# A change to a kernel

A Trainium2 kernel in raw Bass. Each change is traced through the code before it is run; then its result is given, and at the end why.

## The inputs

From the reference program:

~~~python
D_MODEL = 1024
BATCH = 1
SEQ = 512
DEPTH = 1
HEAD_DIM = 64
FOX_HEADS = 6
FOX_WIDTH = FOX_HEADS * HEAD_DIM
POOL_GROUPS = 4
POOL_GROUP_DIM = 64
POOL_WINDOWS = (2, 4, 8, 16)
POOL_WIDTH = POOL_GROUPS * POOL_GROUP_DIM
NSA_HEADS = 6
NSA_KV_HEADS = 2
NSA_REP = NSA_HEADS // NSA_KV_HEADS
NSA_WIDTH = NSA_HEADS * HEAD_DIM
KV_WIDTH = NSA_KV_HEADS * HEAD_DIM
N_BRANCH = 3
CMP_LEN = 32
CMP_STRIDE = 16
CMP_HIDDEN = 256
SEL_BLOCK = 64
SEL_TOPN = 16
WINDOW = 512
FORCE_SCORE = 1.0e4
Q_BLOCK = 128
MIX_WIDTH = FOX_WIDTH + POOL_WIDTH + NSA_WIDTH
IN_SPLITS = (FOX_WIDTH, FOX_WIDTH, FOX_WIDTH, FOX_HEADS, POOL_WIDTH, NSA_WIDTH,
             KV_WIDTH, KV_WIDTH, KV_WIDTH, KV_WIDTH, KV_WIDTH, KV_WIDTH, NSA_HEADS * N_BRANCH)
IN_WIDTH = 3 * FOX_WIDTH + FOX_HEADS + POOL_WIDTH + NSA_WIDTH + 6 * KV_WIDTH + NSA_HEADS * N_BRANCH
MEM_LEN = 256
MEM_HEADS = 4
MEM_HEAD_DIM = D_MODEL // MEM_HEADS
N_GROUPS = 4
EXPERTS_PER_GROUP = 4
FINE_TOP_K = 2
EXPERT_FF = 512
~~~

The reference program's inputs, by name, type and shape:

~~~text
x: float32 [1, 512, 1024]
mem: float32 [1, 256, 1024]
mix_norm_g: float32 [1, 1024]
w_in: float32 [1, 1024, 2584]
fox_forget_b: float32 [1, 6]
pool_w: float32 [1, 4, 64, 64]
pool_scale: float32 [1, 256]
cmp_pe_k: float32 [1, 32, 64]
cmp_pe_v: float32 [1, 32, 64]
cmp_w1_k: float32 [1, 2048, 256]
cmp_w2_k: float32 [1, 256, 64]
cmp_w1_v: float32 [1, 2048, 256]
cmp_w2_v: float32 [1, 256, 64]
nsa_gate_b: float32 [1, 18]
w_out: float32 [1, 1024, 1024]
xattn_norm_g: float32 [1, 1024]
mem_norm_g: float32 [1, 1024]
xattn_wq: float32 [1, 1024, 1024]
xattn_wk: float32 [1, 1024, 1024]
xattn_wv: float32 [1, 1024, 1024]
xattn_wo: float32 [1, 1024, 1024]
ffn_norm_g: float32 [1, 1024]
router_coarse_w: float32 [1, 1024, 4]
router_coarse_b: float32 [1, 4]
router_fine_w: float32 [1, 1024, 16]
router_fine_b: float32 [1, 16]
exp_w_gate: float32 [1, 16, 1024, 512]
exp_w_up: float32 [1, 16, 1024, 512]
exp_w_down: float32 [1, 16, 512, 1024]
final_norm_g: float32 [1024]
~~~

## The kernel

This version passes the check below. Parts that the changes do not touch are left out, as marked.

~~~python
import concourse.bass as bass
from concourse import mybir
from contextlib import ExitStack
F32 = mybir.dt.float32
F32R = mybir.dt.float32r
BF16 = mybir.dt.bfloat16
I32 = mybir.dt.int32
ALU = mybir.AluOpType
ACT = mybir.ActivationFunctionType
AX = mybir.AxisListType
P = 128
D = 1024
KD = D // P
T = 512
NT = T // P
DH = 64
FOX_H = 6
NSA_H = 6
NSA_G = 2
NSA_R = NSA_H // NSA_G
FOX_W = FOX_H * DH
POOL_W = 256
POOL_WINDOWS = (2, 4, 8, 16)
NSA_W = NSA_H * DH
KV_W = NSA_G * DH
SMALL_W = FOX_H + 3 * NSA_H
CMP_LEN, CMP_STRIDE = 32, 16
N_CMP = T // CMP_STRIDE - 1
CMP_PAD = 32
CMP_HID = 256
MEM = 256
MT = MEM // P
MEM_H = 4
NEXP = 16
NGRP = 4
PER = 4
FF = 512
KF = FF // P
EPS = 1e-6
ROUT_W = NGRP + NEXP
PIECE = 2048
RAW = 3
CPART = 1024
SPLIT = 2
MRAW, MSPLIT = 6, 3
RING = 2 * MRAW
DRING = 4
CHUNK = 96
N_CONST, N_CONST2, N_ROWS = 6, 12, 7
PARTS = 3
LAST_ROW = 64 + 2 * PARTS
MAXCH = NEXP + (2 * T) // CHUNK + 1
NLIST = MAXCH + 1
def offsets():
    names = ["fq", "fk", "fv", "ff", "pool", "nq", "kcm", "vcm", "ksl", "vsl", "kwn", "vwn", "gate"]
    widths = [FOX_W, FOX_W, FOX_W, FOX_H, POOL_W, NSA_W] + [KV_W] * 6 + [3 * NSA_H]
    at, out = 0, {}
    for n, w in zip(names, widths):
        out[n] = at
        at += w
    return out
def build(nc, A, C, out):
    O = offsets()
    with ExitStack() as ctx:
        def sb(name, shape, dt=F32):
            return ctx.enter_context(nc.sbuf_tensor(name, shape, dt))
        def sem(name):
            return ctx.enter_context(nc.semaphore(name))
        def dram(name, shape, dt=F32):
            return nc.dram_tensor(name, shape, dt, kind="Internal").ap()
# ... lines 71 to 73 left out
        with nc.sbuf_tensor("ahi", [P, KD, T], F32R) as ahi, nc.sbuf_tensor("alo", [P, KD, T], F32R) as alo:
            pass
        s2_hi = sb("s2_hi", [P, PIECE], F32R)
        s2_lo = sb("s2_lo", [P, PIECE], F32R)
        raw_a = sb("raw_a", [P, 2, PIECE])
        mhi = sb("mhi", [P, KD * MEM], F32R)
        mlo = sb("mlo", [P, KD * MEM], F32R)
        with nc.sbuf_tensor("arena_r", [P, 15040], F32R) as arena_r:
            pass
        arena = sb("arena", [P, 15040])
        with nc.sbuf_tensor("cw_hi", [P, CPART], F32R) as cw_hi, nc.sbuf_tensor("cw_lo", [P, CPART], F32R) as cw_lo:
            pass
        gbc = sb("gbc", [P, D])
        tok = sb("tok", [P, 4, D])
# ... lines 88 to 110 left out
        KcB = sb("KcB", [P, NSA_G, CMP_PAD], F32R)
# ... lines 112 to 124 left out
        ps = [ctx.enter_context(nc.psum_tensor(f"ps{i}", [P, 512], F32)) for i in range(8)]
        h3d = dram("h3d", [T + P, D])
        xod = dram("xod", [T + P, D])
        def carve(at, *shape):
            n = 1
            for s in shape:
                n *= s
            ap = arena[:, at:at + n]
            if len(shape) == 1:
                return ap, at + n
            names = "abc"[:len(shape)]
            spec = f"p ({' '.join(names)}) -> p {' '.join(names)}"
            return ap.rearrange(spec, **{k: s for k, s in zip(names, shape)}), at + n
        Qf, at = carve(0, FOX_H, T)
        Kf, at = carve(at, FOX_H, T)
        fox_end = at
        at += (NSA_H + 2 * NSA_G) * T
        Vf, at = carve(at, NT, FOX_W)
        vs_at = at
        Vs, at = carve(at, NT, KV_W)
        Vw, at = carve(at, NT, KV_W)
        Fb, _ = carve(vs_at, 16, NSA_G, N_CMP)
        Vc, at = carve(at, NSA_G, NSA_R * DH)
        Pc, at = carve(at, NT, NSA_H, CMP_PAD)
        assert at <= 15040
        X, at = carve(0, NT, D)
        QTx, at = carve(at, KD, T)
        KTm, at = carve(at, KD, MEM)
        Vm, at = carve(at, MT, D)
        assert at <= 15040
        raw_x, at = carve(NT * D, MRAW - RAW, PIECE)
        assert at <= NT * D + KD * (T + MEM)
        H3, at = carve(NT * D + KD * (T + MEM), NT, D)
        assert at <= 15040
        first_hot = work[:, 2096:2096 + NT * CHUNK].rearrange("p (t s) -> p t s", t=NT)
        raw_r, _ = carve(0, 2, PIECE)
        raw_h, _ = carve(NT * D + KD * (T + MEM), 2, PIECE)
        sum_bank = (2, 6, 4, 0)
        grid = tok[0:CHUNK, 3, 0:6 * CHUNK].rearrange("s (q j) -> s q j", q=6)
        KG = [tok[:, 2 + b, :].rearrange("p (g t) -> p g t", g=NSA_G) for b in range(2)]
        Pr = [work[:, 512 * b:512 * b + 512] for b in range(3)] + [tok[:, b, 0:512] for b in range(2)]
        PTr = [work[:, 1536 + 512 * b:2048 + 512 * b] for b in range(2)] \
            + [tok[:, b, 512 * c:512 * c + 512] for b, c in ((0, 1), (1, 1), (2, 0), (2, 1))]
        PTc = [[tok[0:NSA_R * CMP_PAD, 3, 512 + 256 * b + P * g:512 + 256 * b + P * (g + 1)] for g in range(NSA_G)]
               for b in range(2)]
        tri = work[:, 0:T]
# ... lines 171 to 176 left out
        rT = work[0:2 * ROUT_W, 2080:2080 + T]
        UW = T + 16
        bf_stage = work[:, 640:640 + 5 * P]
        cumr = work[0:FOX_H, 1600:1600 + 2 * T].rearrange("p (b t) -> p b t", b=2)
        Ub, Sa, Sb = (work[:, UW * b:UW * (b + 1)] for b in range(3))
        pooled = work[:, 3 * UW:3 * UW + 2 * T].rearrange("p (f t) -> p f t", f=2)
        identb, maskb, maskc, sut, ones = (bfc[:, P * b:P * (b + 1)] for b in range(5))
        invw, corr, pscale = pcon[:, :, 0:1], pcon[:, :, 1:17], pscale_t[:, :].unsqueeze(2)
        NB = NSA_G * N_CMP
        by_t = "p (h t) -> p h t"
        QA = arena_r[:, fox_end:fox_end + NSA_H * T].rearrange(by_t, t=T)
        KA = {b: arena_r[:, c:c + NSA_G * T].rearrange(by_t, t=T)
              for b, c in (("s", fox_end + NSA_H * T), ("w", fox_end + (NSA_H + NSA_G) * T))}
        KB = {"s": mlo[:, NSA_G * T:2 * NSA_G * T].rearrange(by_t, t=T), "w": cw_hi[:, :].rearrange(by_t, t=T)}
        qb = [m[:, 0:n * T].rearrange(by_t, t=T) for m, n in ((mhi, 4), (mlo, 2))]
        def QB(h):
            return qb[h // 4][:, h % 4, :]
        blk = [m[:, :].rearrange("p (j m) -> p j m", j=16) for m in (mhi, mlo)]
        gsum = work[0:NB, 512:1024].rearrange("p (k n) -> p k n", k=2)
        memhi = mhi[:, :].rearrange("p (k t) -> p k t", k=KD)
        memlo = mlo[:, :].rearrange("p (k t) -> p k t", k=KD)
        xghi = mhi[:, 0:KD * CHUNK].rearrange("p (k t) -> p k t", k=KD)
        xglo = mlo[:, 0:KD * CHUNK].rearrange("p (k t) -> p k t", k=KD)
        hehi = mhi[:, KD * CHUNK:KD * CHUNK + KF * CHUNK].rearrange("p (k t) -> p k t", k=KF)
        helo = mlo[:, KD * CHUNK:KD * CHUNK + KF * CHUNK].rearrange("p (k t) -> p k t", k=KF)
        sg, he = work[0:CHUNK, 0:FF], work[0:CHUNK, FF:2 * FF]
        at, cut = 0, []
        for w in (MAXCH, 4, NEXP, NT, NLIST + 1, 1, CHUNK):
            cut.append(tabs[:, at:at + w])
            at += w
        hgrid, tiew, eiota, tokid, cgrid, dummy, siota = cut
        def cols(w, c0, n):
            return w[:, c0:c0 + n].rearrange("(k p) n -> p k n", p=P)
# ... lines 210 to 213 left out
        KEY = {}
        def piece(key, loads, grps):
            KEY[key] = len(pieces)
            for kind, idx, c0, n, eng in grps:
                groups.append((len(pieces), kind, idx, c0, n, eng))
            pieces.append(loads)
        def two(key, w, c0, eng="act"):
            piece(key, [(0, cols(w, c0, 256))], [("F", f, f * P, P, eng) for f in range(2)])
        def pair(key, w, c0, c1, *eng):
            piece(key, [(0, cols(w, c0, P)), (P, cols(w, c1, P))],
                  [("F", f, f * P, P, eng[f] if eng else "act") for f in range(2)])
# ... lines 225 to 235 left out
        HALVED = {("nq0", 0): 1, ("nq0", 1): 2, ("nq1", 0): 3, ("nq1", 1): 4, ("win", 0): 5}
        NPART = 8
        cmp_w = [A[f"cmp_w1_{c}"][0].rearrange("(i j p) n -> i p j n", j=4, p=P) for c in "kv"]
        part_after = {(key, f): 2 * m + f for m, key in enumerate(("fq0", "fk0", "nq0", "nq1")) for f in range(2)}
        def quarter(key, w, b, tiles, eng):
            src = w[512 * (b % 2):512 * (b % 2 + 1), 512 * (b // 2):512 * (b // 2 + 1)]
            piece(key, [(0, src.rearrange("(k p) n -> p k n", p=P))],
                  [("H", t, b % 2, 512, eng if b % 2 else None) for t in range(tiles)])
# ... lines 244 to 253 left out
        ND = len(pieces)
        NMP = ND + 4
# ... lines 256 to 258 left out
        ORDER = sorted(KEY, key=KEY.get)
# ... lines 260 to 281 left out
        def moe_raw(m):
            i = m % RING
            if i < RAW:
                return raw[:, (ND + i) % RAW, :]
            home = (raw_x, raw_x, raw_x, raw_r, raw_r, raw_a, raw_a, raw_h, raw_h)[i - RAW]
            return home[:, i - RAW if i < MRAW else i % 2, :]
        def moe_full(m):
            i = m % RING
            if i < RAW:
                return raw_full[(ND + i) % RAW], raw_need[ND - RAW + i] + 16 * (m // RING + 1)
            return rawx_full[i - RAW], 16 * (m // RING + 1)
        def moe_split(m):
            i = m % MSPLIT
            if i < SPLIT:
                return whi[:, (ND + i) % SPLIT, :], wlo[:, (ND + i) % SPLIT, :]
            return s2_hi[:, :], s2_lo[:, :]
        LATE_SPLITS = (KEY["win"], ND - 2, ND - 1)
        def evacs(g, eng):
            return sum(x[5] == eng for x in groups[:g + 1])
        UN = []
# ... lines 302 to 304 left out
        UX = [(i, "x", h, MT) for i in range(NT) for h in range(MEM_H)]
        LAG_T, LAG_V = 3, 5
# ... lines 307 to 330 left out
            def job(self, k):
                u = k - LAG_V
                if not self.score(u) or self.sidx[u] % self.by < self.by - 1:
                    return None
                return self.sidx[u] // self.by
            def out_of(self, j):
                if self.by == 1:
                    return j, True, True
                i, r = divmod(j, 9)
                if r < 3:
                    return 6 * i + r, True, True
                return 6 * i + 3 + (r - 3) // 2, r % 2 == 1, r % 2 == 0
            def bank(self, q):
                return ps[5 + q % 3]
            def score(self, u):
                return 0 <= u < len(self.units) and self.units[u][1] != "c"
            def has(self, u):
                return 0 <= u < len(self.units)
            def place(self, q):
                i, p = divmod(q, self.outs)
                t = slice(i * P, (i + 1) * P)
                if self.by == 1:
                    return slice(2 * p, 2 * p + 2), t
                f = p if p < 3 else p + 2
                return slice(f, f + 1), t
        PA = Phase("A", UN, 0)
        PX = Phase("X", UX, 72)
# ... lines 358 to 364 left out
        const_in = sem("const_in")
        const2_in = sem("const2_in")
        small_in = sem("small_in")
        rows_in = sem("rows_in")
        x_full = [sem(f"x_full{t}") for t in range(NT)]
        mem_in = [sem(f"mem_in{t}") for t in range(MT)]
# ... lines 371 to 398 left out
        cw_hi_done = sem("cw_hi_done")
        cw_lo_done = sem("cw_lo_done")
        cw_used = sem("cw_used")
        gelu_done = sem("gelu_done")
        gpart_done = sem("gpart_done")
        gsum_done = sem("gsum_done")
        pad_zero = sem("pad_zero")
        vwT_done = sem("vwT_done")
        vw_tp = sem("vw_tp")
        gT_mm = sem("gT_mm")
        gT_done = sem("gT_done")
        kv2_mm = sem("kv2_mm")
        kc_hi = sem("kc_hi")
        kc_done = sem("kc_done")
        qk_hi = sem("qk_hi")
        qb_done = sem("qb_done")
        vc_done = sem("vc_done")
        pad_done = sem("pad_done")
        cs_done = sem("cs_done")
        csub_done = sem("csub_done")
        cexp_done = sem("cexp_done")
        pc_done = sem("pc_done")
        pooled_done = sem("pooled_done")
        mix_mm = sem("mix_mm")
        mix_hi = sem("mix_hi")
        mix_lo = sem("mix_lo")
        dch = sem("dve_chain")
        ach = sem("act_chain")
        route_mm = sem("route_mm")
        rT_done = sem("rT_done")
        scaled_done = sem("router_scaled")
# ... lines 430 to 470 left out
        def wait_consumed(eng, n):
            eng.wait_ge(grp_done, of_piece[n][-1] + 1)
        @block.sync
        def _(sp):
            def load_piece(n):
                if n >= RAW:
                    sp.wait_ge(lo_done, n - RAW + 1)
                for c0, src in pieces[n]:
                    w = src.shape[2]
                    dst = raw[:, n % RAW, :].rearrange("p (k n) -> p k n", k=src.shape[1])[:, :, c0:c0 + w]
                    sp.dma_start(dst, src).then_inc(raw_full[n % RAW], 16)
# ... lines 482 to 490 left out
            sp.dma_start(wsm[:, :, 0:FOX_H], cols(win, O["ff"], FOX_H)).then_inc(small_in, 16)
            sp.dma_start(wsm[:, :, FOX_H:SMALL_W], cols(win, O["gate"], 3 * NSA_H)).then_inc(small_in, 16)
            def load_part(i):
                if i:
                    sp.wait_ge(cw_lo_done, i)
                else:
                    sp.wait_ge(ntp_done, 2 * NT)
                sp.dma_start(cw_raw.rearrange("p (j n) -> p j n", j=4), cmp_w[i // 4][i % 4]).then_inc(cw_in, 16)
# ... lines 499 to 524 left out
            def load_expert(w, e, half_, m):
                src = w[bass.ds(e, 1), :, :].rearrange("e (p k) f -> p (e k f)", p=P)
                src = src[:, PIECE * half_:PIECE * (half_ + 1)]
                sp.dma_start(moe_raw(m), src).then_inc(moe_full(m)[0], 16)
# ... lines 529 to 554 left out
            def load_turn(j, m0, loads):
                for i, (w, e) in enumerate(loads):
                    sp.wait_ge(lo_done, 6 * (j - 2) + (ND + i + 1))
                    load_expert(w, e, i % 2, m0 + i)
            def expert_of(c):
                return sp.value_load(etab[0:1, bass.ds(c, 1)], min_val=0, max_val=NEXP - 1)
            def load_middle(j, m0):
                e, before, after = expert_of(j), expert_of(j - 1), expert_of(j + 1)
                load_turn(j, m0, ((wu, e), (wu, e), (wd, before), (wd, before), (wg, after), (wg, after)))
# ... lines 564 to 581 left out
        def _(pool):
# ... lines 583 to 586 left out
            def rms(q):
                pool.wait_ge(ss_done, q + 1)
                pool.tensor_scalar(stat[:, 1, q:q + 1], stat[:, 0, q:q + 1], 1.0 / D, EPS, ALU.mult, ALU.add)\
                    .then_inc(ms_done, 1)
                pool.wait_ge(ms_done, q + 1)
                pool.tensor_tensor(stat[:, 2, q:q + 1], stat[:, 1, q:q + 1], half[:, :], ALU.pow).then_inc(rms_done, 1)
# ... lines 593 to 595 left out
            pool.dma_start(bias24[:, 0:FOX_H], A["fox_forget_b"].to_broadcast([P, FOX_H])).then_inc(const_in, 16)
            pool.dma_start(bias24[:, FOX_H:], A["nsa_gate_b"].to_broadcast([P, 3 * NSA_H])).then_inc(const_in, 16)
            for kv, c in enumerate("kv"):
                pool.dma_start(pe2[:, kv, :], A[f"pe_{c}"]).then_inc(const_in, 16)
            pool.dma_start(gf[:, :], A["ffn_norm_g"].rearrange("a (k p) -> p (a k)", p=P),
                           allow_slow_non_contiguous=True).then_inc(const_in, 16)
            pool.dma_start(bf_stage, C["bf"]).then_inc(const2_in, 16)
            pool.dma_start(pcon[:, :, :], C["pool"]).then_inc(const2_in, 16)
            pool.dma_start(pscale_t[:, :], A["pscale"]).then_inc(const2_in, 16)
            for kv, c in enumerate("kv"):
                pool.dma_start(w2[:, kv, :, :], A[f"cmp_w2_{c}"][0].rearrange("(k p) n -> p k n", p=P))\
                    .then_inc(const2_in, 16)
            pool.wait_ge(pad_done, 1)
            for g in range(4):
                lo = DH * (g % 2)
                pool.dma_start(wpool[lo:lo + DH, g // 2, lo:lo + DH], A["pool_w"][0, g]).then_inc(const2_in, 16)
            pool.dma_start(tabs[:, :], C["tabs"]).then_inc(const2_in, 16)
            pool.dma_start(rbias[:, 0:NGRP], A["router_coarse_b"].to_broadcast([P, NGRP])).then_inc(const2_in, 16)
            pool.dma_start(rbias[:, NGRP:], A["router_fine_b"].to_broadcast([P, NEXP])).then_inc(const2_in, 16)
            pool.wait_ge(h_done, NT)
            pool.memset(arena[64:P, 0:fox_end], 0.0).then_inc(rows_zero, 1)
            pool.wait_ge(rows_zero, 1)
            pool.dma_start(Qf[65:66, :, :], C["ones"]).then_inc(rows_in, 16)
            pool.dma_start(Kf[64:65, :, :], C["ones"]).then_inc(rows_in, 16)
            pool.dma_start(KcB[64:LAST_ROW, :, :], C["crows"]).then_inc(rows_in, 16)
            pool.wait_ge(f_done, 2)
            pool.wait_ge(cw_used, NPART)
            for m in (mhi, mlo, cw_hi):
                pool.memset(m[64:P, :].bitcast(F32), 0.0).then_inc(rows_zero, 1)
            pool.wait_ge(rows_zero, 4)
            for b in range(2):
                h0, n = 4 * b, (4, 2)[b]
                pool.dma_start(qb[b][64:LAST_ROW, 0:n, :], C["qrows"][:, h0:h0 + n, :]).then_inc(rows_in, 16)
            for b in "sw":
                pool.dma_start(KB[b][64:LAST_ROW, :, :], C["krows"]).then_inc(rows_in, 16)
            for q in range(NT, N4):
                rms(q)
            pool.wait_ge(zero_out, 32)
            for t in range(NT):
                pool.wait_ge(h3_out[t], 16)
            pool.wait_ge(xo_out, 16 * NT)
            pool.wait_ge(list_done, 2)
            def copy_tokens(dst, c):
                pool.tensor_tensor(dst[0:CHUNK, :], ltok[0:CHUNK, bass.ds(c, 1)], zeroi[0:CHUNK, :], ALU.add).then_inc(steps, 1)
            def copy_weights(c):
                pool.tensor_tensor(yw[0:CHUNK, :], lwt[0:CHUNK, bass.ds(c, 1)], spare[0:CHUNK, 0:1], ALU.add)\
                    .then_inc(yw_done, 1)
            def pause():
                pool.tensor_tensor(spare[:, 1:2], spare[:, 0:1], spare[:, 0:1], ALU.add).then_inc(steps, 1)
            def gather(rows_):
                pool.indirect_dma_start(tok[0:CHUNK, 0, :], None, h3d,
                                        bass.IndirectOffsetOnAxis(ap=rows_, axis=0)).then_inc(xg_in, 16)
            def add():
                pool.indirect_dma_start(xod, bass.IndirectOffsetOnAxis(ap=yidx[0:CHUNK, :], axis=0),
                                        tok[0:CHUNK, 2, :], None, compute_op=ALU.add).then_inc(y_out, 16)
# ... lines 651 to 660 left out
            def add_rows(j, n):
                copy_tokens(yidx, j - 1)
                pool.wait_ge(steps, n)
                pool.wait_ge(y_done, 2 * j)
                pause()
                add()
# ... lines 667 to 688 left out
        def _(act):
            a = nc.scalar
            chain = [0]
            def link(ins):
                chain[0] += 1
                ins.then_inc(ach, 1)
                act.wait_ge(ach, chain[0])
            act.dma_start(ident[:, :], C["ident"]).then_inc(ident_in, 16)
            g_x, g_m, g_f, g_o = (A[n] for n in ("xattn_norm_g", "mem_norm_g", "ffn_norm_g", "final_norm_g"))
            def split(n):
                act.wait_ge(raw_full[n % RAW], raw_need[n])
                if n >= SPLIT:
                    wait_consumed(act, n - SPLIT)
                a.activation(whi[:, n % SPLIT, :], raw[:, n % RAW, :], ACT.Copy).then_inc(hi_done, 1)
            def split_expert(m, h=None):
                full, need = moe_full(m)
                act.wait_ge(full, need if h is None else 16 * h + need)
                if m < SPLIT:
                    wait_consumed(act, ND + m - SPLIT)
                elif m < MSPLIT:
                    act.wait_ge(route_mm, 2)
                else:
                    free = m - MSPLIT + 1
                    act.wait_ge(used, free if h is None else RING * h + free)
                a.activation(moe_split(m)[0], moe_raw(m), ACT.Copy).then_inc(hi_done, 1)
            def square(q, src, dst=None):
                if NT <= q < N3:
                    act.wait_ge(ntp_done, 2 * (q - 1))
                a.activation(tok[:, 2 + q % 2, :] if dst is None else dst, src, ACT.Square, accum_out=stat[:, 0, q:q + 1]).then_inc(ss_done, 1)
            def norm_hi(q, dst, t):
                for b in range(2):
                    act.wait_ge(ntp_done, 2 * q + b + 1)
                    src = ps[4 + 2 * (q % 2) + b][:, :].rearrange("p (k t) -> p k t", k=4)
                    a.activation(dst[:, 4 * b:4 * b + 4, t * P:(t + 1) * P], src, ACT.Copy).then_inc(ntp_hi, 1)
            def part_hi(i):
                if i == 0:
                    act.wait_ge(h_done, NX + NT)
                act.wait_ge(cw_in, 16 * (i + 1))
                act.wait_ge(cw_used, i)
                a.activation(cw_hi[:, :], cw_raw, ACT.Copy).then_inc(cw_hi_done, 1)
            def heads_out(dst, h0, bank, scale, last_inc=True):
                a.activation(dst[0:64, h0, :], bank[0:64, :], ACT.Copy, scale=scale)
                return a.activation(dst[0:64, h0 + 1, :], bank[64:128, :], ACT.Copy, scale=scale)
            def halves_in(key, idx, bank):
                for e in range(2):
                    rows_ = slice(64 * e, 64 * e + 64)
                    if (key, idx) in (("nq1", 1), ("win", 0)):
                        K_ = KA["s" if key == "nq1" else "w"]
                        a.activation(K_[0:64, e, :], bank[rows_, :], ACT.Copy)
                        ins = a.activation(K_[64:128, e, :], bank[rows_, :], ACT.Copy)
                    else:
                        h = (4 if key == "nq1" else 2 * idx) + e
                        ins = a.activation(QA[rows_, h, :], bank[rows_, :], ACT.Copy, scale=DH ** -0.5)
                return ins
            def compress_in(kv, bank):
                for g in range(NSA_G):
                    a.activation(KG[kv][0:64, g, :], bank[64 * g:64 * g + 64, :], ACT.Copy)
                    ins = a.activation(KG[kv][64:128, g, 0:T - 1], bank[64 * g:64 * g + 64, 1:T], ACT.Copy)
                return ins
# ... lines 748 to 793 left out
            def split_after(n):
                if n + SPLIT < ND:
                    split(n + SPLIT)
                else:
                    split_expert(n + SPLIT - ND)
            def dense(n):
                evacuate(n)
                if n not in LATE_SPLITS:
                    split_after(n)
            def square_x(t):
                act.wait_ge(x_full[t], 16)
                square(NX + t, X[:, t, :], tok[:, t, :])
# ... lines 806 to 836 left out
            def compress_exp(b):
                act.wait_ge(csub_done, b + 1)
                v = Pc[:, :, NSA_R * b:NSA_R * (b + 1), :]
                a.activation(v, v, ACT.Exp).then_inc(cexp_done, 1)
            def mixed_hi(f):
                act.wait_ge(const2_in, 16 * N_CONST2)
                act.wait_ge(mix_mm, f + 1)
                a.activation(ahi[:, 3 + f, :], ps[6 + f][:, :], ACT.Copy, scale=pscale[:, f, :]).then_inc(mix_hi, 1)
            for n in range(4, KEY["out0"]):
# ... lines 846 to 866 left out
                if key == "nq1":
                    act.wait_ge(qk_hi, 3)
                    for e in range(2):
                        src = QA[64 * e:64 * e + 64, :, :].bitcast(F32)
                        a.activation(qb[0][0:64, e:4:2, :], src[:, e:4:2, :], ACT.Copy).then_inc(qb_done, 1)
                        a.activation(qb[1][0:64, e, :], src[:, 4 + e, :], ACT.Copy).then_inc(qb_done, 1)
                    act.wait_ge(gT_mm, 1)
                    a.activation(gT[:, :, :, :].rearrange("p a b c -> p (a b c)"), ps[6][:, 0:8 * N_CMP], ACT.Copy)\
# ... lines 875 to 956 left out
            def square_last(t):
                act.wait_ge(evac["dve"], evacs(of_piece[ND - 1][t], "dve"))
                square(N3 + t, X[:, t, :], H3[:, t, :])
            def router_out(b):
                act.wait_ge(route_mm, b + 1)
                a.activation(rT[:, 2 * P * b:2 * P * (b + 1)], ps[b][0:2 * ROUT_W, 0:2 * P], ACT.Copy).then_inc(rT_done, 1)
# ... lines 963 to 974 left out
            R = work[:, 0:2048]
# ... lines 976 to 979 left out
            def xg_hi_out(n):
                for b in range(2):
                    act.wait_ge(xg_tp, n + b + 1)
                    a.activation(xghi[:, 4 * b:4 * b + 4, :], ps[2 + b][:, 0:4 * CHUNK].rearrange("p (k t) -> p k t", k=4),
                                 ACT.Copy).then_inc(xg_hi, 1)
            def silu(n_used, j):
                act.wait_ge(used, n_used)
                act.wait_ge(he_done, j)
                a.activation(sg, ps[0][0:CHUNK, :], ACT.Silu).then_inc(silu_done, 1)
            def he_hi_out(n):
                act.wait_ge(he_tp, n)
                a.activation(hehi, ps[6][:, 0:KF * CHUNK].rearrange("p (k t) -> p k t", k=KF), ACT.Copy).then_inc(he_hi, 1)
            def y_out_half(b, n_used, bank=4):
                act.wait_ge(used, n_used)
                a.activation(tok[0:CHUNK, 2, 512 * b:512 * b + 512], ps[bank + b][0:CHUNK, :], ACT.Copy,
                             scale=yw[0:CHUNK, :]).then_inc(y_done, 1)
# ... lines 996 to 1043 left out
        def _(dve):
            v = nc.vector
            chain = [0]
            def mark(ins):
                chain[0] += 1
                ins.then_inc(dch, 1)
                return chain[0]
            def link(ins):
                dve.wait_ge(dch, mark(ins))
# ... lines 1053 to 1056 left out
            link(v.memset(KcA[:, :, :].bitcast(F32), 0.0))
            v.memset(KcB[:, :, :].bitcast(F32), 0.0).then_inc(pad_done, 1)
            dve.wait_ge(ident_in, 16)
            for s, n in ((fold_s, SMALL_W), (fold_r, ROUT_W)):
                v.tensor_tensor(s[:, :], ident[0:2 * n, 0:n], ident[0:2 * n, n:2 * n], ALU.add).then_inc(fold_done, 1)
            def split(n):
                dve.wait_ge(hi_done, n + 1)
                v.tensor_tensor(wlo[:, n % SPLIT, :], raw[:, n % RAW, :], whi[:, n % SPLIT, :].bitcast(F32),
                                ALU.subtract).then_inc(lo_done, 1)
            def split_expert(m, h=None):
                n = ND + m + 1
                dve.wait_ge(hi_done, n if h is None else RING * h + n)
                hi, lo = moe_split(m)
                v.tensor_tensor(lo, moe_raw(m), hi.bitcast(F32), ALU.subtract).then_inc(lo_done, 1)
            def by_lane(ap):
                return ap.rearrange("t (q k) -> t q k", k=KD)
            def norm(q, src, dst=None):
                dve.wait_ge(rms_done, q + 1)
                dst = tok[:, 2 + q % 2, :] if dst is None else dst
                gain = gbc[:, :]
                if N3 <= q < N4:
                    dst, src, gain = dst.rearrange("t (k q) -> t q k", k=KD), by_lane(src), by_lane(gain)
                v.scalar_tensor_tensor(dst, src, stat[:, 2, q:q + 1], gain, ALU.mult, ALU.mult).then_inc(h_done, 1)
            def norm_lo(q, dst, hi, t):
                for b in range(2):
                    dve.wait_ge(ntp_hi, 2 * q + b + 1)
                    src = ps[4 + 2 * (q % 2) + b][:, :].rearrange("p (k t) -> p k t", k=4)
                    sl = (slice(None), slice(4 * b, 4 * b + 4), slice(t * P, (t + 1) * P))
                    v.tensor_tensor(dst[sl], src, hi[sl].bitcast(F32), ALU.subtract).then_inc(ntp_lo, 1)
            def part_lo(i):
                dve.wait_ge(cw_hi_done, i + 1)
                v.tensor_tensor(cw_lo[:, :], cw_raw, cw_hi[:, :].bitcast(F32), ALU.subtract).then_inc(cw_lo_done, 1)
            def pool_tile(f, bank):
                v.tensor_copy(Ub[:, 16:UW], bank[:, :]).then_inc(evac["dve"], 1)
# ... lines 1091 to 1103 left out
            def emit_rows(f, half_, s):
                r = slice(64 * half_, 64 * half_ + 64)
                link(v.tensor_tensor(pooled[r, f, 0:16], s[r, 16:32], corr[r, f, :], ALU.mult))
                link(v.scalar_tensor_tensor(pooled[r, f, 0:16], pooled[r, f, 0:16], invw[r, f, :],
                                            Ub[r, 16:32], ALU.mult, ALU.subtract))
                ins = v.scalar_tensor_tensor(pooled[r, f, 16:T], s[r, 32:UW], invw[r, f, :], Ub[r, 32:UW],
                                             ALU.mult, ALU.subtract)
                if half_:
                    ins.then_inc(pooled_done, 1)
                    dve.wait_ge(pooled_done, f + 1)
# ... lines 1114 to 1128 left out
            def compress_lo(kv):
                dve.wait_ge(fhi_done, kv + 1)
                v.tensor_tensor(blk[kv][:, :, 64:64 + NB], Fb.rearrange("p a b c -> p a (b c)"),
                                blk[kv][:, :, 0:NB].bitcast(F32), ALU.subtract).then_inc(flo_done, 1)
            def halves_lo(key, idx, bank):
                if (key, idx) == ("nq1", 1):
# ... lines 1135 to 1166 left out
            def split_after(n):
                if n + SPLIT < ND:
                    split(n + SPLIT)
                else:
                    split_expert(n + SPLIT - ND)
            def dense(n):
                evacuate(n)
                if n not in LATE_SPLITS:
                    split_after(n)
# ... lines 1176 to 1184 left out
            dve.wait_ge(sm_hi, 1)
            v.tensor_tensor(wsm2[:, :, SMALL_W:], wsm[:, :, :], wsm2[:, :, 0:SMALL_W].bitcast(F32), ALU.subtract)\
                .then_inc(sm_lo, 1)
            dense(1)
            dve.wait_ge(smallT_mm, 1)
            v.tensor_copy(zT, ps[5][0:2 * SMALL_W, :]).then_inc(zT_done, 1)
            dve.wait_ge(const_in, 16 * N_CONST)
            compress_blocks(0)
            compress_lo(0)
# ... lines 1194 to 1199 left out
            dve.wait_ge(sm_hi, 2)
            v.tensor_tensor(wrt2[:, :, ROUT_W:], wrt, wrt2[:, :, 0:ROUT_W].bitcast(F32), ALU.subtract).then_inc(sm_lo, 1)
            def gate_logits():
                dve.wait_ge(small_mm, 1)
                z4 = ps[4][:, 0:NT * SMALL_W].rearrange("p (t c) -> p t c", t=NT)
                bb = bias24[:, :].unsqueeze(1).to_broadcast([P, NT, SMALL_W])
                link(v.tensor_tensor(zz[:, 0, :, :], z4, bb, ALU.add))
                link(v.tensor_scalar(zz[:, 1, :, :], zz[:, 0, :, :], -1.0, None, ALU.mult))
                link(v.tensor_tensor(zz[:, 1, :, 0:FOX_H], zz[:, 0, :, 0:FOX_H], zz[:, 1, :, 0:FOX_H], ALU.min))
                v.tensor_scalar(zz[:, 4, :, 0:FOX_H], zz[:, 0, :, 0:FOX_H], 0.0, None, ALU.min).then_inc(z_done, 1)
                dve.wait_ge(zexp_done, 2)
                dve.wait_ge(z_done, 1)
                v.tensor_tensor(zz[:, 4, :, 0:FOX_H], zz[:, 4, :, 0:FOX_H], zz[:, 3, :, 0:FOX_H], ALU.subtract)\
                    .then_inc(lf_done, 1)
                link(v.tensor_scalar(zz[:, 5, :, FOX_H:], zz[:, 2, :, FOX_H:], 1.0, None, ALU.add))
                v.reciprocal(zz[:, 5, :, FOX_H:], zz[:, 5, :, FOX_H:]).then_inc(gate_done, 1)
            dve.wait_ge(const2_in, 16 * N_CONST2)
            v.tensor_copy(bfc[:, :], bf_stage).then_inc(bf_done, 1)
            for n in range(3, KEY["out0"]):
                if ORDER[n] == "pool":
                    dve.wait_ge(gT_mm, 1)
                    dve.wait_ge(cumrow_in, 32)
                    link(v.memset(Ub[:, 0:16], 0.0))
                    link(v.memset(Sa[:, 0:16], 0.0))
                    link(v.memset(Sb[:, 0:16], 0.0))
                first = part_after.get((ORDER[n], 0), NPART)
                for i in range(first + 1, min(first + 3, NPART)):
                    part_lo(i)
                if ORDER[n] in ("nq1", "pool"):
                    evacuate(n)
                elif ORDER[n] not in ("fv1", "win"):
                    dense(n)
                if n == 3:
                    gate_logits()
                if ORDER[n] in ("fk0", "nq1"):
                    kv = int(ORDER[n] == "nq1")
                    dve.wait_ge(gpart_done, kv + 1)
                    v.tensor_tensor(gsum[:, kv, :], ps[6 + kv][0:NB, 0:CMP_HID], gsum[:, kv, :], ALU.add)\
                        .then_inc(gsum_done, 1)
                    if kv:
                        split_after(n)
                if ORDER[n] == "pool":
                    dve.wait_ge(kc_hi, 2)
                    v.tensor_tensor(KcB[0:64, :, 0:N_CMP], ps[4][0:64, 0:2 * N_CMP].rearrange("p (g c) -> p g c", g=NSA_G),
                                    KcA[0:64, :, 0:N_CMP].bitcast(F32), ALU.subtract).then_inc(kc_done, 1)
                    split_after(n)
                    dve.wait_ge(kv2_mm, 2)
                    for g in range(NSA_G):
                        for r in range(NSA_R):
                            ins = v.tensor_copy(Vc[CMP_PAD * r:CMP_PAD * r + N_CMP, g, DH * r:DH * (r + 1)],
                                                ps[5][0:N_CMP, DH * g:DH * (g + 1)])
                    ins.then_inc(vc_done, 1)
                if ORDER[n] == "fv1":
                    HB = NSA_R * NT
                    for b in range(2):
                        dve.wait_ge(cs_done, b + 1)
                        s3 = ps[6 + b][:, 0:HB * CMP_PAD].rearrange("p (i r c) -> p i r c", i=NT, c=CMP_PAD)
                        p3 = Pc[:, :, NSA_R * b:NSA_R * (b + 1), :]
                        m = cst[:, 0, HB * b:HB * (b + 1)].rearrange("p (i r) -> p i r", i=NT)
                        link(v.tensor_reduce(m, s3, AX.X, ALU.max))
                        link(v.tensor_scalar(m, m, -1e20, None, ALU.max))
                        v.tensor_tensor(p3, s3, m.unsqueeze(3).to_broadcast([P, NT, NSA_R, CMP_PAD]), ALU.subtract)\
                            .then_inc(csub_done, 1)
                    dve.wait_ge(cexp_done, 2)
# ... lines 1264 to 1269 left out
                    link(v.tensor_tensor(cst[:, 4, :].rearrange("p (t h) -> p t h", t=NT),
                                         cst[:, 3, :].rearrange("p (t h) -> p t h", t=NT), gates[:, :, :, 0], ALU.mult))
                    v.tensor_tensor(pall, pall, cst[:, 4, :].unsqueeze(2).to_broadcast([P, 2 * HB, CMP_PAD]), ALU.mult)\
                        .then_inc(pc_done, 1)
                    split_after(n)
            evacuate(KEY["win"])
            def attention(ph, k0=0, k1=None):
                for k in range(k0, ph.steps if k1 is None else k1):
# ... lines 1278 to 1298 left out
                    if ph is PA and u - LAG_V in range(2):
                        f = u - LAG_V
                        dve.wait_ge(mix_hi, f + 1)
                        v.scalar_tensor_tensor(alo[:, 3 + f, :], ps[6 + f][:, :], pscale[:, f, :],
                                               ahi[:, 3 + f, :].bitcast(F32), ALU.mult, ALU.subtract).then_inc(mix_lo, 1)
                    j = ph.job(k)
                    if j is not None and ph.out_of(j)[2]:
# ... lines 1306 to 1337 left out
            def norm_last(t):
                norm(N3 + t, X[:, t, :], H3[:, t, :])
# ... lines 1340 to 1349 left out
            R = work[:, 0:2048]
            def r3(at, c, t=NT):
                return R[:, at:at + t * c].rearrange("p (t c) -> p t c", t=t)
            L = r3(0, ROUT_W)
# ... lines 1354 to 1360 left out
            bc4 = [P, NT, 4]
            v.tensor_tensor(sh, Lc, cm.to_broadcast(bc4), ALU.subtract).then_inc(r_step, 1)
            def first_max(src, at, top):
                e, m, o = r3(at, 4), r3(at + 16, 1), r3(at + 20, 4)
                link(v.tensor_tensor(e, src, top.to_broadcast(bc4), ALU.is_equal))
                link(v.tensor_tensor(e, e, tiew[:, :].unsqueeze(1).to_broadcast(bc4), ALU.mult))
                link(v.tensor_reduce(R[:, at + 16:at + 20], e, AX.X, ALU.max))
                link(v.tensor_tensor(o, e, m.to_broadcast(bc4), ALU.is_equal))
                return o
# ... lines 1370 to 1382 left out
            o2 = first_max(f4b, 308, m2)
            v.tensor_tensor(R[:, 388:392], R[:, 304:308], R[:, 240:244], ALU.subtract).then_inc(r_step, 1)
            oh = [R[:, 400 + 64 * b:464 + 64 * b].rearrange("p (t g e) -> p t g e", t=NT, g=NGRP) for b in range(2)]
            for o, ok in zip(oh, (o1, o2)):
# ... lines 1387 to 1435 left out
            NC = 2 * NT
            ge = tok[:, 1, 0:NC * (NLIST + 1)].rearrange("p (m c) -> p m c", m=NC)
            B = tok[:, 1, 256:256 + NC * 3 * NLIST].rearrange("p (m b c) -> p m b c", m=NC, b=3)
# ... lines 1439 to 1455 left out
            def xg_lo_out(n):
                for b in range(2):
                    dve.wait_ge(xg_hi, n + b + 1)
                    v.tensor_tensor(xglo[:, 4 * b:4 * b + 4, :], ps[2 + b][:, 0:4 * CHUNK].rearrange("p (k t) -> p k t", k=4),
                                    xghi[:, 4 * b:4 * b + 4, :].bitcast(F32), ALU.subtract).then_inc(xg_lo, 1)
            xg_lo_out(0)
            split_after(ND - 1)
# ... lines 1463 to 1468 left out
            NO = MAXCH - NEXP
# ... lines 1470 to 1484 left out
            def gated(n_silu, n_used, n_tp=None):
                dve.wait_ge(silu_done, n_silu)
                dve.wait_ge(used, n_used)
                if n_tp is not None:
                    dve.wait_ge(he_tp, n_tp)
                lanes = "s (q k) -> s q k"
                v.tensor_tensor(he.rearrange("s (k q) -> s q k", k=KF), sg.rearrange(lanes, k=KF),
                                ps[1][0:CHUNK, :].rearrange(lanes, k=KF), ALU.mult).then_inc(he_done, 1)
            def he_lo_out(n):
                dve.wait_ge(he_hi, n)
                v.tensor_tensor(helo, ps[6][:, 0:KF * CHUNK].rearrange("p (k t) -> p k t", k=KF), hehi.bitcast(F32),
                                ALU.subtract).then_inc(he_lo, 1)
            split_expert(3)
            split_expert(4)
# ... lines 1499 to 1531 left out
            for r in range(2):
                for b in range(2):
                    dve.wait_ge(y_hi_done, 2 * r + b + 1)
                    v.scalar_tensor_tensor(y_lo[r][b], ps[(4, 0)[r] + b][0:CHUNK, :], yw_last[0:CHUNK, r:r + 1],
                                           y_hi[r][b].bitcast(F32), ALU.mult, ALU.subtract).then_inc(y_lo_done, 1)
            def add_last(t):
                dve.wait_ge(x_full[t], 48)
                dve.wait_ge(sum_mm, t + 1)
                for b in range(2):
                    ins = v.tensor_tensor(X[:, t, 512 * b:512 * b + 512], ps[sum_bank[t] + b][:, :],
                                          X[:, t, 512 * b:512 * b + 512], ALU.add)
                ins.then_inc(sum_done, 1)
# ... lines 1544 to 1551 left out
        def _(pe):
            mm = nc.tensor.matmul
            def three(out_, ahi_, alo_, bhi_, blo_, first, last):
                mm(out_, ahi_, bhi_, start=first, stop=False)
                mm(out_, ahi_, blo_, start=False, stop=False)
                return mm(out_, alo_, bhi_, start=False, stop=last)
            def part(i):
                kv, q = i // 4, i % 4
                bank = ps[6 + kv]
# ... lines 1561 to 1634 left out
            def compress_scores(b, k):
                w = NSA_R * CMP_PAD
                if k == 0:
                    pe.wait_ge(kc_done, 1)
                    pe.wait_ge(bf_done, 1)
                    pe.wait_ge(rows_in, 16 * N_ROWS)
                    pe.wait_ge(qb_done, 4)
                    mm(ps[6 + b][:, 0:NT * w].rearrange("p (i r c) -> p i r c", i=NT, r=NSA_R), identb,
# ... lines 1643 to 1670 left out
            def narrow(bank, w2, n, t0, w):
                for k in range(KD):
                    x_hi, x_lo = ahi[:, k, t0:t0 + w], alo[:, k, t0:t0 + w]
                    if k == KD - 1:
                        mm(bank[0:n, 0:w], w2[:, k, 0:n], x_lo, start=False, stop=False)
                    ins = mm(bank[0:2 * n, 0:w], w2[:, k, :], x_hi, start=(k == 0), stop=(k == KD - 1))
                    if k < KD - 1:
                        mm(bank[0:n, 0:w], w2[:, k, 0:n], x_lo, start=False, stop=False)
                return ins
            def to_tokens(bank, src, fold, n):
                for t in range(NT):
                    ins = mm(bank[:, t * n:(t + 1) * n], src[:, t * P:(t + 1) * P], fold[:, :], start=True, stop=True)
                return ins
# ... lines 1684 to 1691 left out
            pe.wait_ge(lf_done, 1)
            pe.wait_ge(const_in, 16 * N_CONST)
            for t in range(NT):
                ins = mm(ps[5][0:FOX_H, t * P:T], zz[:, 4, t, 0:FOX_H], tri[:, 0:T - t * P],
                         start=(t == 0), stop=(t == NT - 1))
            ins.then_inc(cum_mm, 1)
            for n in range(5, KEY["out0"]):
                dense(n)
                if ORDER[n] == "pool":
                    pe.wait_ge(gT_done, 1)
                    pe.wait_ge(const2_in, 16 * N_CONST2)
                    for hb in range(2):
                        ins = mm(ps[4][0:DH, 0:2 * N_CMP], w2[:, 0, hb, :], gT[:, 0, hb, :],
# ... lines 1705 to 1729 left out
            def first_transposes():
                pe.wait_ge(evac["act"], evacs(win_vwn, "act"))
                pe.wait_ge(vc_done, 1)
                for t in range(NT):
                    ins = nc.tensor.transpose(ps[5][:, t * P:(t + 1) * P], vwT[:, t * P:(t + 1) * P], ident[:, :])
                ins.then_inc(vw_tp, 1)
                pe.wait_ge(kc_done, 1)
                pe.wait_ge(pc_done, 1)
# ... lines 1738 to 1860 left out
            B = tok[:, 1, 256:256 + 2 * NT * 3 * NLIST].rearrange("p (m b) -> p m b", m=2 * NT)
# ... lines 1862 to 1865 left out
            def in_piece(bank, m, half_):
                hi, lo = (x.rearrange("p (k f) -> p k f", k=KF) for x in moe_split(m))
                for k in range(KF):
                    kk = KF * half_ + k
                    ins = three(bank[0:CHUNK, :], xghi[:, kk, :], xglo[:, kk, :], hi[:, k, :], lo[:, k, :],
                                kk == 0, kk == KD - 1)
                ins.then_inc(used, 1)
            def down_piece(m, half_, bank):
                hi, lo = (x.rearrange("p (k c f) -> p k c f", k=2, c=2) for x in moe_split(m))
                for k in range(2):
                    kk = 2 * half_ + k
                    for c in range(2):
                        ins = three(ps[bank + c][0:CHUNK, :], hehi[:, kk, :], helo[:, kk, :], hi[:, k, c, :], lo[:, k, c, :],
                                    kk == 0, kk == KF - 1)
                ins.then_inc(used, 1)
            def xg_transposes():
                for b in range(2):
                    for m in range(4):
                        c = (4 * b + m) * P
                        ins = nc.tensor.transpose(ps[2 + b][:, m * CHUNK:(m + 1) * CHUNK], tok[0:CHUNK, 0, c:c + P],
                                                  ident[0:CHUNK, 0:CHUNK])
                    ins.then_inc(xg_tp, 1)
            def he_transposes():
                for m in range(KF):
                    ins = nc.tensor.transpose(ps[6][:, m * CHUNK:(m + 1) * CHUNK], he[:, m * P:(m + 1) * P],
                                              ident[0:CHUNK, 0:CHUNK])
                ins.then_inc(he_tp, 1)
# ... lines 1893 to 1932 left out
            def place_rows(t, r):
                for b in range(2):
                    pe.wait_ge(y_lo_done, 2 * r + b + 1)
                    out_ = ps[sum_bank[t] + b][:, :]
                    hot = last_hot[r][:, t * P:(t + 1) * P]
                    mm(out_, hot, y_hi[r][b], start=(r == 0), stop=False)
                    ins = mm(out_, hot, y_lo[r][b], start=False, stop=(r == 1))
                return ins
# ... lines 1941 to 1947 left out
_INS = ["x", "mem", "mix_norm_g", "w_in", "fox_forget_b", "pool_w", "cmp_w1_k", "cmp_w2_k", "cmp_w1_v",
# ... lines 1949 to 1951 left out
def constants():
    import numpy as np
    f = np.float32
    i = np.arange(P)
    neg = f(-1e30)
    c_end = np.arange(CMP_PAD) * CMP_STRIDE + CMP_LEN - 1
    tok_ = np.arange(NT)[None, :] * P + i[:, None]
    maskc = np.where(tok_[:, :, None] >= c_end[None, None, :], f(0), neg)
    bf = np.concatenate([np.eye(P), np.where(i[None, :] <= i[:, None], 0, neg), maskc.reshape(P, -1),
                         i[:, None] < i[None, :], np.ones((P, P))], axis=1).astype(f)
    pool = np.zeros((P, 2, 17), f)
    for g, w in enumerate(POOL_WINDOWS):
        r = slice(64 * (g % 2), 64 * (g % 2) + 64)
        pool[r, g // 2, 0] = 1.0 / w
        pool[r, g // 2, 1:17] = w / np.minimum(np.arange(16) + 1, w)
    slopes = np.exp2(f(-8.0) * np.arange(1, NSA_H + 1, dtype=f) / f(NSA_H)).astype(f)
    t = np.arange(T, dtype=f)
    rest = np.stack([-slopes[:, None] * t[None, :], np.repeat(slopes[:, None], T, 1)]).astype(f)
    parts = []
    for _ in range(PARTS):
        top = (rest.view(np.uint32) & np.uint32(0xFFFF0000)).view(f)
        parts.append(top)
        rest = rest - top
    qrows = np.concatenate(parts)
    krows = np.concatenate([np.stack([np.ones((NSA_G, T)), np.repeat(t[None], NSA_G, 0)])] * PARTS).astype(f)
    crows = np.concatenate([np.stack([np.ones((NSA_G, CMP_PAD)), np.repeat(c_end[None], NSA_G, 0)])] * PARTS).astype(f)
    row = np.concatenate([np.arange(MAXCH), [4, 3, 2, 1], np.arange(NEXP)]).astype(f)
    tabs = np.concatenate([np.repeat(row[None], P, 0), tok_, np.repeat(CHUNK * np.arange(NLIST + 1)[None], P, 0),
                           T + i[:, None], np.repeat(i[None, :CHUNK], P, 0)], axis=1).astype(f)
    return {"ident": np.eye(P, dtype=f), "tri": (np.arange(T)[None, :] >= i[:, None]).astype(f), "bf": bf,
            "pool": pool, "tabs": tabs, "qrows": qrows, "krows": krows, "crows": crows,
            "ones": np.ones((1, FOX_H, T), f)}
def kernel(**inputs):
    import numpy as _np
    import concourse.bacc as _bacc
    from concourse.bass_utils import run_bass_kernel_spmd as _run
    nc = _bacc.Bacc("TRN2", target_bir_lowering=False, num_devices=1)
    arrays = {}
    def give(name, a):
        a = _np.ascontiguousarray(a)
        arrays[name] = a
        return nc.dram_tensor(name, a.shape, mybir.dt.from_np(a.dtype), kind="ExternalInput").ap()
    A = {n: give(f"in_{n}", _np.asarray(inputs[n])) for n in _INS}
# ... lines 1995 to 1998 left out
    C = {n: give(f"c_{n}", a) for n, a in constants().items()}
    out = nc.dram_tensor("out_0", (1, T, D), F32, kind="ExternalOutput").ap()
# ... lines 2001 to 2004 left out
~~~

## The check

Each version is built for the chip and then run in the instruction-level simulator with its race detector on. The run must end, and the outputs must be finite and agree with the reference within bounds. A version can fail by a data race, a semaphore race, a deadlock, NaN or inf, wrong values, a read of memory that it has not written, or a refusal by the build. The simulator fills memory that was never written with NaN and refuses most reads of bytes that still belong to an earlier tile. The race detector takes semaphore waits and drains, with what follows from them, as order. Queue order serves between TensorE's matmuls and transposes, except in the row-tile case below; on another engine it does not order a compute instruction's write after an earlier compute instruction's read, whatever the distance. It also counts as data races, when nothing orders them, two engines on one PSUM bank and 32-partition quadrant, reads included; two matmuls from different row tiles of one tiling mode into one bank and quadrant; and two Pool instructions in which different Q7 cores both read or both write the same 16 partitions, the cores being counted from each operand's start partition. A wait on an engine's compute instruction covers its earlier compute instructions. Most reads of SBUF or PSUM bytes last written under another tensor's name are refused, padding included.

## Change 1, to the kernel above

~~~diff
--- before.py
+++ after.py
@@ -46,9 +46,7 @@
 RING = 2 * MRAW
 DRING = 4
 CHUNK = 96
-N_CONST, N_CONST2, N_ROWS = 6, 12, 7
-PARTS = 3
-LAST_ROW = 64 + 2 * PARTS
+N_CONST, N_CONST2, N_ROWS = 6, 13, 16
 MAXCH = NEXP + (2 * T) // CHUNK + 1
 NLIST = MAXCH + 1
 def offsets():
@@ -189,6 +187,7 @@
               for b, c in (("s", fox_end + NSA_H * T), ("w", fox_end + (NSA_H + NSA_G) * T))}
         KB = {"s": mlo[:, NSA_G * T:2 * NSA_G * T].rearrange(by_t, t=T), "w": cw_hi[:, :].rearrange(by_t, t=T)}
         qb = [m[:, 0:n * T].rearrange(by_t, t=T) for m, n in ((mhi, 4), (mlo, 2))]
+        q_stage, q_hi, q_lo = (w[0:2 * NSA_H, 0:T] for w in (raw_a[:, 0, :], s2_hi, s2_lo))
         def QB(h):
             return qb[h // 4][:, h % 4, :]
         blk = [m[:, :].rearrange("p (j m) -> p j m", j=16) for m in (mhi, mlo)]
@@ -411,6 +410,7 @@
         kc_hi = sem("kc_hi")
         kc_done = sem("kc_done")
         qk_hi = sem("qk_hi")
+        qrow_lo = sem("qrow_lo")
         qb_done = sem("qb_done")
         vc_done = sem("vc_done")
         pad_done = sem("pad_done")
@@ -610,6 +610,7 @@
                 lo = DH * (g % 2)
                 pool.dma_start(wpool[lo:lo + DH, g // 2, lo:lo + DH], A["pool_w"][0, g]).then_inc(const2_in, 16)
             pool.dma_start(tabs[:, :], C["tabs"]).then_inc(const2_in, 16)
+            pool.dma_start(q_stage, C["qrows"].rearrange("r h t -> (r h) t")).then_inc(const2_in, 16)
             pool.dma_start(rbias[:, 0:NGRP], A["router_coarse_b"].to_broadcast([P, NGRP])).then_inc(const2_in, 16)
             pool.dma_start(rbias[:, NGRP:], A["router_fine_b"].to_broadcast([P, NEXP])).then_inc(const2_in, 16)
             pool.wait_ge(h_done, NT)
@@ -617,17 +618,23 @@
             pool.wait_ge(rows_zero, 1)
             pool.dma_start(Qf[65:66, :, :], C["ones"]).then_inc(rows_in, 16)
             pool.dma_start(Kf[64:65, :, :], C["ones"]).then_inc(rows_in, 16)
-            pool.dma_start(KcB[64:LAST_ROW, :, :], C["crows"]).then_inc(rows_in, 16)
+            for r in (64, 66):
+                pool.dma_start(KcB[r:r + 2, :, :], C["crows"]).then_inc(rows_in, 16)
             pool.wait_ge(f_done, 2)
+            pool.wait_ge(qrow_lo, 1)
             pool.wait_ge(cw_used, NPART)
             for m in (mhi, mlo, cw_hi):
                 pool.memset(m[64:P, :].bitcast(F32), 0.0).then_inc(rows_zero, 1)
             pool.wait_ge(rows_zero, 4)
             for b in range(2):
                 h0, n = 4 * b, (4, 2)[b]
-                pool.dma_start(qb[b][64:LAST_ROW, 0:n, :], C["qrows"][:, h0:h0 + n, :]).then_inc(rows_in, 16)
+                for part, rows_ in enumerate((q_hi, q_lo)):
+                    for r in range(2):
+                        at = 64 + 2 * part + r
+                        pool.dma_start(qb[b][at:at + 1, 0:n, :], rows_[NSA_H * r + h0:NSA_H * r + h0 + n, :])                            .then_inc(rows_in, 16)
             for b in "sw":
-                pool.dma_start(KB[b][64:LAST_ROW, :, :], C["krows"]).then_inc(rows_in, 16)
+                for r in (64, 66):
+                    pool.dma_start(KB[b][r:r + 2, :, :], C["krows"]).then_inc(rows_in, 16)
             for q in range(NT, N4):
                 rms(q)
             pool.wait_ge(zero_out, 32)
@@ -1215,6 +1222,8 @@
                 v.reciprocal(zz[:, 5, :, FOX_H:], zz[:, 5, :, FOX_H:]).then_inc(gate_done, 1)
             dve.wait_ge(const2_in, 16 * N_CONST2)
             v.tensor_copy(bfc[:, :], bf_stage).then_inc(bf_done, 1)
+            link(v.tensor_copy(q_hi, q_stage))
+            v.tensor_tensor(q_lo, q_stage, q_hi.bitcast(F32), ALU.subtract).then_inc(qrow_lo, 1)
             for n in range(3, KEY["out0"]):
                 if ORDER[n] == "pool":
                     dve.wait_ge(gT_mm, 1)
@@ -1966,15 +1975,9 @@
         pool[r, g // 2, 1:17] = w / np.minimum(np.arange(16) + 1, w)
     slopes = np.exp2(f(-8.0) * np.arange(1, NSA_H + 1, dtype=f) / f(NSA_H)).astype(f)
     t = np.arange(T, dtype=f)
-    rest = np.stack([-slopes[:, None] * t[None, :], np.repeat(slopes[:, None], T, 1)]).astype(f)
-    parts = []
-    for _ in range(PARTS):
-        top = (rest.view(np.uint32) & np.uint32(0xFFFF0000)).view(f)
-        parts.append(top)
-        rest = rest - top
-    qrows = np.concatenate(parts)
-    krows = np.concatenate([np.stack([np.ones((NSA_G, T)), np.repeat(t[None], NSA_G, 0)])] * PARTS).astype(f)
-    crows = np.concatenate([np.stack([np.ones((NSA_G, CMP_PAD)), np.repeat(c_end[None], NSA_G, 0)])] * PARTS).astype(f)
+    qrows = np.stack([-slopes[:, None] * t[None, :], np.repeat(slopes[:, None], T, 1)]).astype(f)
+    krows = np.stack([np.ones((NSA_G, T)), np.repeat(t[None], NSA_G, 0)]).astype(f)
+    crows = np.stack([np.ones((NSA_G, CMP_PAD)), np.repeat(c_end[None], NSA_G, 0)]).astype(f)
     row = np.concatenate([np.arange(MAXCH), [4, 3, 2, 1], np.arange(NEXP)]).astype(f)
     tabs = np.concatenate([np.repeat(row[None], P, 0), tok_, np.repeat(CHUNK * np.arange(NLIST + 1)[None], P, 0),
                            T + i[:, None], np.repeat(i[None, :CHUNK], P, 0)], axis=1).astype(f)
~~~

### Trace

1. Hunks in order.
   - Constants: `N_CONST2` 12→13, `N_ROWS` 7→16; `PARTS` and `LAST_ROW` go.
   - New views: `q_stage` = `raw_a[0:12, 0, 0:512]`, `q_hi` = `s2_hi[0:12, 0:512]`, `q_lo` = `s2_lo[0:12, 0:512]`.
   - New semaphore `qrow_lo`.
   - Pool: one more DMA, into `q_stage`, on `const2_in`.
   - Pool: `crows` as two DMAs, a wait on `qrow_lo`, eight one-row DMAs into `qb`, four `krows` DMAs, all on `rows_in`.
   - DVE: a copy into `q_hi` and a subtract into `q_lo` after the `bfc` copy.
   - Host: `qrows`, `krows` and `crows` lose the three-part split.

2. Count `const2_in`. The DMAs are `bf`, `pool`, `pscale` (3), `w2` twice (5), `wpool` four times (9), `tabs` (10), `q_stage` (11), `rbias` twice (13). All users wait for `16 * N_CONST2` = 208, the full sum, so no partial count is relied on.

3. Count `rows_in`. Ones: 2. `KcB`: 2, making 4. `qb`: 2 banks × 2 parts × 2 rows = 8, making 12. `KB`: 2 × 2 = 4, making 16. `pe.wait_ge(rows_in, 16 * N_ROWS)` asks for 256, which is reached exactly.

4. Row indices. For b=0, part=0, r=0: destination partition 64, source rows 0:4. For b=0, part=1, r=1: partition 67, source rows 6:10. For b=1, part=1, r=1: partition 67, source rows 10:12. The source has 12 rows, so all are in bounds. Rows 64 and 66 pair with the ones rows of `krows`; 65 and 67 pair with `t`. Rows 68 up are zero from the Pool memsets, and in `KcB` from the DVE memset. The destination is [1, n, 512] against a source of [n, 512]: element counts agree and the source steps partitions in its leading dim only. Whether the builder wants equal ranks is not printed.

5. Precision. `q_hi` is the value rounded on its way into F32R, and `q_lo` is the remainder. The other operand holds 1 or an integer of at most 511. This is the same hi/lo scheme as `whi`/`wlo`, so nothing gross is lost in the numbers themselves.

6. Could the new wait deadlock? `qrow_lo` comes from DVE after `const2_in` reaches 208. Every one of those 13 DMAs is issued by Pool before its `qrow_lo` wait, and `wait_ge(h_done, NT)` lies after them. The DVE chain wait between copy and subtract comes from `link`, which counts its own increment and orders the read of `q_hi` after the write. No cycle appears.

7. Who else owns the bytes of `raw_a`, `s2_hi` and `s2_lo`? The allocation lines decide this:
   `with nc.sbuf_tensor("ahi", [P, KD, T], F32R) as ahi, nc.sbuf_tensor("alo", [P, KD, T], F32R) as alo:` with body `pass`.
   The context closes at once, so both ranges are released while the handles stay in use. The following allocations are `s2_hi`, `s2_lo` and `raw_a`. Sizes per partition: `ahi` 8·512·4 = 16384 bytes, `alo` 16384. Then `s2_hi` 2048·4 = 8192, `s2_lo` 8192, `raw_a` 2·2048·4 = 16384. Both groups total 32768. So `s2_hi` covers `ahi` k=0..3, `s2_lo` covers `ahi` k=4..7, and `raw_a` covers `alo` k=0..7.

8. Is that aliasing real or an accident of reading? The same idiom gives `arena_r` and `arena` one range of 15040 words, and `QA`, `KA` are cut from `arena_r` at offsets reserved in `arena`. The ACT side agrees as well: for the first split that uses `s2`, `split_expert` has `elif m < MSPLIT: act.wait_ge(route_mm, 2)`, a wait for the router matmuls. These read `ahi`, so `s2` is free only once `ahi` is finished with. The suspicion is supported from two sides.

9. Place the new views. `q_stage` sits on `alo[0:12, 0, 0:512]`, all 512 tokens of k=0 on 12 partitions. `q_hi` sits on `ahi[0:12, 0, :]`, and `q_lo` on `ahi[0:12, 4, :]`.

10. Live users at that time. `norm_lo` writes `dst[sl]` on DVE for the normalised x, and `norm_hi` writes the hi part on ACT. `narrow` reads `ahi[:, k, t0:t0 + w]` and `alo[:, k, t0:t0 + w]` on PE. The dense projections read the same activations; the body of PE's `dense` is left out, but the DVE loop `for n in range(3, KEY["out0"])` shows that the input projections (`nq1`, `pool`, `fv1`, `win`) still lie ahead when `q_hi` is written.

11. Is the `q_stage` DMA ordered against those? Among the printed waits ahead of it are `pad_done` (a DVE memset at the start) and those inside `rms`, on `ss_done` and `ms_done`. None covers all of `ntp_lo`, which `norm_lo` increments. `wait_ge(h_done, NT)` stands after the DMA, and even that would cover only `norm`. Nor do the printed lines of `norm_lo` wait on `const2_in`: they wait on `ntp_hi`. So the DMA write into `alo` k=0 and the DVE writes of the same bytes for t=1..3 are unordered. The DMA is asynchronous, and only its full semaphore count shows that its data has landed, as the Trainium skill's DMA page states. Some Pool lines before it are left out, but a wait there for all of `norm_lo` would not help: PE would then still read `alo` unordered.

12. Then the DVE writes. After `bfc`, `q_hi` is written over `ahi` k=0 and `q_lo` over k=4. DVE's `const2_in` wait says nothing of PE having finished its later projections, and no wait on PE stands between. PE's reads of `ahi` for the following pieces are unordered with both writes. Their data would also be wrong: 12 contraction rows at k=0 and at k=4 replaced by slope values.

13. Other consequences. PE reading `alo` or `ahi` after a write under `raw_a` or `s2_hi` would also be refused for the name, and so would DVE reading `q_stage` if `norm_lo` wrote last. These need a read after a conflicting write, while the unordered pair of writes on `alo` k=0 is met at the second write.

14. Weighing. Counters, indices and the host tables hold. The staging views lie on live activation bytes. The earliest conflict is the Pool DMA into `raw_a` against DVE's `norm_lo` on `alo`, followed by the DVE writes to `s2_hi` and `s2_lo` against PE's reads of `ahi`. The unordered accesses should be reported as a data race; the refused read under another name ranks second and wrong values third.

Verdict before the run: it fails with a data race (chance of passing: 4 in 100).

### Result

The version failed with a data race.

~~~text
RaceCondition: Single-core race (core 0)
WRITE(raw_a) without proper synchronization with prior op READ(alo) which is PE instruction #43, but this WRITE is only synchronized with PE instructions through #25. The current op is SDMA packets on SWDGE queue 0 (qPoolDynamic) engines 0,1,2,3,4,5,6,7,8,9,10,11 (#16 on engine 0).
Prior Instruction I-3433 :  PE Matmult out=[dt.float32@ps1_set:[[512, 128], [1, 256]]] in=[dt.float32r@whi_set:[[4096, 128], [1, 256]], dt.float32r@alo_set+128:[[4096, 128], [1, 128]]] start_tensor_calc=False stop_tensor_calc=False tile_size=(128, 128) tile_position=(0, 0) 
Current Instruction I-609 :  PL DMACopy out=[dt.float32@raw_a_set:[[4096, 12], [1, 512]]] in=[dt.float32@c_qrows_set:[[512, 12], [1, 512]]] queue=qPoolDynamic mode=Copy oob_is_err=True cce_op=AluOpType.bypass single_packet=False ant_dge_precooked=False  update:S[const2_in]+=16
~~~

## Trying a fix

Step 7 placed `raw_a` over `alo`, and step 11 found its DMA unordered there. The message names `raw_a`, the PE read of `alo` by Matmult I-3433 (PE #43), and DMACopy I-609, ordered only through PE #25. Step 12's `s2_hi` and `s2_lo` writes have the same slip. `Pc` is idle until scores follow the `rows_in` wait.

~~~diff
--- before.py
+++ after.py
@@ -144,4 +144,5 @@
         Fb, _ = carve(vs_at, 16, NSA_G, N_CMP)
         Vc, at = carve(at, NSA_G, NSA_R * DH)
+        pc_at = at
         Pc, at = carve(at, NT, NSA_H, CMP_PAD)
         assert at <= 15040
@@ -188,5 +189,7 @@
         KB = {"s": mlo[:, NSA_G * T:2 * NSA_G * T].rearrange(by_t, t=T), "w": cw_hi[:, :].rearrange(by_t, t=T)}
         qb = [m[:, 0:n * T].rearrange(by_t, t=T) for m, n in ((mhi, 4), (mlo, 2))]
-        q_stage, q_hi, q_lo = (w[0:2 * NSA_H, 0:T] for w in (raw_a[:, 0, :], s2_hi, s2_lo))
+        QW = T // 2
+        q_stage, q_hi, q_lo = (w[0:4 * NSA_H, pc_at + QW * b:pc_at + QW * (b + 1)]
+                               for b, w in enumerate((arena, arena_r, arena_r)))
         def QB(h):
             return qb[h // 4][:, h % 4, :]
@@ -611,5 +614,5 @@
                 pool.dma_start(wpool[lo:lo + DH, g // 2, lo:lo + DH], A["pool_w"][0, g]).then_inc(const2_in, 16)
             pool.dma_start(tabs[:, :], C["tabs"]).then_inc(const2_in, 16)
-            pool.dma_start(q_stage, C["qrows"].rearrange("r h t -> (r h) t")).then_inc(const2_in, 16)
+            pool.dma_start(q_stage, C["qrows"].rearrange("r h (s t) -> (r h s) t", s=2)).then_inc(const2_in, 16)
             pool.dma_start(rbias[:, 0:NGRP], A["router_coarse_b"].to_broadcast([P, NGRP])).then_inc(const2_in, 16)
             pool.dma_start(rbias[:, NGRP:], A["router_fine_b"].to_broadcast([P, NEXP])).then_inc(const2_in, 16)
@@ -632,5 +635,6 @@
                     for r in range(2):
                         at = 64 + 2 * part + r
-                        pool.dma_start(qb[b][at:at + 1, 0:n, :], rows_[NSA_H * r + h0:NSA_H * r + h0 + n, :])                            .then_inc(rows_in, 16)
+                        pool.dma_start(qb[b][at:at + 1, 0:n, :].rearrange("p h (s t) -> p (h s) t", s=2),
+                                       rows_[2 * (NSA_H * r + h0):2 * (NSA_H * r + h0 + n), :]).then_inc(rows_in, 16)
             for b in "sw":
                 for r in (64, 66):
~~~

The three views fill the 768 columns of `Pc` exactly, as 24 half rows of 256. DVE first overwrites them after `cs_done`, which follows PE's wait for all sixteen `rows_in` DMAs, and the eight of those into `qb` follow `qrow_lo`. Counts stay 208 and 256, and no SBUF is added. The risks are a left-out early user of the `Pc` bytes, the builder's view of the folded DMA shapes, and how DVE rounds its copy into F32R. Passing is more likely than not. Chance of passing: 73 in 100.

The patched version passed the check.

The pass confirms that nothing the check sees conflicts with the staging rows in the `Pc` bytes; the patched version was not run on a chip. The patch cures the fault: it moves the bytes and adds no wait, the DMA still goes out early, and no part of the change is given up. "`Pc` is idle" rested partly on left-out lines, a guess that the run bore out. No run tested moving `q_hi` and `q_lo` alone.

## Why change 1 failed

The deciding rule is the check's: between a DMA and PE only waits or drains, with what follows from them, give order, and nothing makes this DMA wait for PE's last read of `alo`. Before the change no printed line wrote these bytes under their later names until the experts' loads and splits. For `s2_hi` and `s2_lo` the printed guard is `act.wait_ge(route_mm, 2)`.

A chip would be harmed too. No wait holds the DMA back until those matmuls are done, so slope rows can replace activations before the matmuls read them. The skill's overview calls unsynchronised access to the same memory a real hazard.

The trace in hindsight. The forecast was right. Step 7 decided it, by reading the closed `with` as released space; step 9 put `q_stage` on `alo` k=0, and step 11 saw that PE reads it unordered.

Step 5 is false: "an integer of at most 511". `c_end` reaches 31 * 16 + 31 = 527.

Step 14 ranked "DVE's `norm_lo` on `alo`" first; the reported pair is the DMA against a PE read of `alo`. Whether the DMA is also unordered with `norm_lo` is not shown. Step 11 claimed that while Pool lines were left out, so it rested partly on a guess. Its remark that a wait on `h_done` "would cover only `norm`" is false under the check, where a wait on an engine's compute instruction covers its earlier compute instructions: any `norm_lo` that DVE ran before that `norm` would be covered too.

Step 12 is false where it calls PE's reads of `ahi` for all the following pieces unordered. DVE splits the later pieces inside the loop, after it has written `q_hi` and `q_lo`. PE's matmuls that use such a piece's `wlo` must follow that split, and a wait on it covers DVE's earlier writes. Reads of `ahi` that come only after such a wait are no race with those writes, though where they reach the overwritten bytes they would be refused for the name and would get wrong values.

The predicted writes of `q_hi` and `q_lo` over `ahi` were not run to a report. The patched version makes them in the `Pc` bytes instead. The result settles the aliasing doubt of step 8 for `raw_a` over `alo`; for `s2_hi` and `s2_lo` it rests on the allocation sizes.

To carry over. When a change stages data in an existing buffer, work out which released tensor's bytes it occupies, and check that waits order each new access against every conflicting access through the older handle, and that the new data does not replace values that are still to be read.
